# A change to a kernel

A Trainium2 kernel in raw Bass. Each change is traced through the code before it is run; then its result is given, and at the end why.

## The inputs

From the reference program:

~~~python
D_MODEL = 1024
BATCH = 1
SEQ = 256
DEPTH = 2
CHUNK = 64
N_META = 16
N_MIXERS = 2
EPS = 1e-6
GLA_HEADS = 4
GLA_KEY = D_MODEL // 2
GLA_DK = GLA_KEY // GLA_HEADS
GLA_DV = D_MODEL // GLA_HEADS
GLA_GATE_RANK = 16
GLA_TAU = 16.0
GLA_IN = 2 * GLA_KEY + 2 * D_MODEL
ATT_HEADS = 8
ATT_HEAD_DIM = D_MODEL // ATT_HEADS
KV_LATENT = 256
IDX_HEADS = 8
IDX_DIM = 64
TOPK_MAX = 256
Q_BLOCK = 128
DSA_IN = ATT_HEADS * ATT_HEAD_DIM + KV_LATENT + IDX_HEADS * IDX_DIM + IDX_DIM + IDX_HEADS
REL_BUCKETS = 32
REL_MAX_DIST = 128
D_FF = -(-(8 * D_MODEL) // (3 * 256)) * 256
N_GLA = (DEPTH + 1) // 2
N_DSA = DEPTH // 2
N_A = DEPTH // 2
N_B = DEPTH - N_A
LEFT_CHUNKS = 8
BAND = (LEFT_CHUNKS + 1) * CHUNK
PAD = LEFT_CHUNKS * CHUNK
D_RNN = D_MODEL
LRU_BLOCKS = 8
LRU_BW = D_RNN // LRU_BLOCKS
CONV_W = 4
LRU_C = 8.0
N_HEADS = 16
HEAD_DIM = D_MODEL // N_HEADS
MAX_REL = 2 * CHUNK
MIN_REL = -(CHUNK - 1)
NREL = MAX_REL - MIN_REL + 1
D_FF_2 = 4 * D_MODEL
def setup_inputs(seed=0):
    out = dict(first_inputs(seed))
    for name, value in second_inputs(seed + 1).items():
        if name != "x":
            out[name + "_2"] = value
    return out
def setup_inputs(seed=0):
    import zlib
    import numpy as np
    out = dict(_drawn_inputs(seed))
    spreads = {}
    factors = {'dsa_g_kv': 3.384,
     'a_b_gate_2': 8.0,
     'kv_norm_2': 4.582,
     'k_norm_2': 8.0,
     'b_norm_2': 8.0,
     'b_q_norm_2': 8.0,
     'b_rel_bias_2': 7.367}
    for name, (base, spread) in spreads.items():
        noise = np.random.default_rng([zlib.crc32(name.encode()), seed]).standard_normal(out[name].shape)
        drawn = base * np.exp(spread * noise) if base else spread * noise
        out[name] = __import__('jax').numpy.asarray(drawn.astype(out[name].dtype))
    for name, factor in factors.items():
        out[name] = (out[name] * factor).astype(out[name].dtype)
    return out
~~~

## The kernel

This version passes the check below. Parts that the changes do not touch are left out, as marked.

~~~python
from contextlib import ExitStack
import concourse.bass as bass
import numpy as np
from concourse import mybir
F32 = mybir.dt.float32
F32R = mybir.dt.float32r
BF16 = mybir.dt.bfloat16
ALU = mybir.AluOpType
ACT = mybir.ActivationFunctionType
AX = mybir.AxisListType
P = 128
D = 1024
KD = D // P
META = 16
SEQ = 256
T = META + SEQ
ROW = 320
LAST_ROW_SHIFT = 16
EPS = 1e-6
CHUNK = 64
GLA_HEADS, GLA_DK, GLA_DV, RANK = 4, 128, 256, 16
DV_TILES = GLA_DV // P
FF = 2816
FFT = FF // P
ATT_HEADS = 8
LATENT = 256
IDX_HEADS, IDX_DIM, TOPK = 8, 64, 64
FF2T = 4 * D // P
HEADS2, HD2 = 16, 64
NREL2 = 192
LRU_C = 8.0
# ... lines 32 to 38 stand in the diff
NEG_INADMISSIBLE = -1.0e38
NEG_TAKEN = -3.0e38
MASKED = -1.0e30
TILES = 8
RING = 4
WARM_UP = 14
AHEAD = 3
PHASES = [("a1", 1), ("k", 4), ("v", 8), ("q", 4), ("r", 8), ("gla_out", 8),
          ("ffn0_in", 2 * FFT), ("ffn0_out", 3 * KD),
          ("dsa_c", 3), ("dsa_qidx", 4), ("dsa_q", 4), ("uk", 2), ("uv", 2), ("dsa_q2nd", 4), ("dsa_out", 8),
          ("ffn1_in", 2 * FFT), ("ffn1_out", 3 * KD),
          ("lru_in", 18), ("lru_out", 8), ("mlp0_in", FF2T), ("mlp0_out", 4 * KD),
          ("k2", 8), ("q2", 8), ("v2", 8), ("o2", 8), ("mlp1_in", FF2T), ("mlp1_out", 4 * KD)]
LRU_IN = ["r0", "r1", "r2", "r3", "r4", "r5", "g0", "r6", "r7", "y0", "y1", "g1", "y2", "y3", "y4", "y5", "y6", "y7"]
LRU_BANK = {t: i for i, t in enumerate(t for t in LRU_IN if t[0] != "g")}
FIRST, UNITS = {}, 0
for _name, _n in PHASES:
    FIRST[_name] = UNITS
    UNITS += _n
MT_OF = [("k", 4), ("v", 8), ("q", 4), ("r", 8), ("gla_out", 8), ("ffn0_in", 44), ("ffn0_out", 8),
         ("dsa_c", 3), ("dsa_qidx", 4), ("dsa_q", 4), ("dsa_q2nd", 4), ("dsa_out", 8),
         ("ffn1_in", 44), ("ffn1_out", 8), ("lru_in", 16), ("lru_out", 8),
         ("mlp0_in", 32), ("mlp0_out", 8), ("k2", 8), ("q2", 8), ("o2", 8), ("mlp1_in", 32),
         ("mlp1_out", 8)]
# ... lines 63 to 75 left out
C_ID, C_GSEL, C_HSEL, C_PAIR, C_GBRD = 0, 128, 160, 288, 290
C_HBRD = C_GBRD + 512
NCONST = C_HBRD + 1024
def shape_constants():
    c = np.zeros((P, NCONST), np.float32)
    c[:, C_ID:C_ID + P] = np.eye(P)
    for m in range(KD):
        c[:, C_GSEL + 4 * m + m // 2] = 1.0
        for half in range(2):
            c[64 * half:64 * half + 64, C_HSEL + 16 * m + 2 * m + half] = 1.0
# ... lines 86 to 116 left out
def build(nc, hT, weights, cols, w_a2, bias1_rows, bias2_rows, constants, outT):
    ctx = ExitStack()
    with ctx:
# ... lines 120 to 141 left out
        con = sb("con", [P, NCONST])
# ... lines 143 to 151 left out
        ident = con[:, C_ID:C_ID + P]
# ... lines 153 to 242 left out
        v2 = get("v2", [P, 2, D])
        q2 = get("q2", [P, KD, SEQ])
        sq2 = get("sq2", [P, 4, SEQ])
# ... lines 246 to 248 left out
        hbrd = get("hbrd", [HEADS2, D], F32R)
        rstd_tok = get("rstd_tok", [P, 2])
        k2std = get("k2std", [HEADS2, SEQ])
        k2rs = get("k2rs", [HEADS2, SEQ])
        k2rs_hi = get("k2rs_hi", [HEADS2, SEQ], F32R)
        k2rs_lo = get("k2rs_lo", [HEADS2, SEQ], F32R)
        q2std = get("q2std", [HEADS2, 2, SEQ])
        q2rs = get("q2rs", [P, 2, 2 * HEADS2])
        gkq = get("gkq", [P, 1])
        bias2 = get("bias2", [P, HEADS2, SEQ])
        lg2 = get("lg2", [P, 2, 2, SEQ])
        pe2 = get("pe2", [P, 2, 2, SEQ])
        pn2 = get("pn2", [P, 2, 2, SEQ])
        pt2 = get("pt2", [P, 2, 2 * SEQ])
        nmx2 = get("nmx2", [P, 2 * HEADS2])
        rs2 = get("rs2", [P, 2 * HEADS2])
        ri2 = get("ri2", [P, 2 * HEADS2])
        o2_hi, o2_lo = xq_hi, xq_lo
        stack.close()
        def bank(name):
            return ctx.enter_context(nc.psum_tensor(name, [P, 512], F32))
        acc = [bank(f"acc{b}") for b in range(4)]
        stat = bank("stat")
        pa = [bank("pa0"), bank("pa1")]
# ... lines 273 to 279 stand in the diff
        raw_loaded = [sem(f"raw_loaded{s}") for s in range(RING)]
        hi_ready = sem("hi_ready")
        lo_ready = sem("lo_ready")
        units_used = sem("units_used")
        acc_free = sem("acc_free")
        h_loaded = [sem(f"h_loaded{n}") for n in range(4)]
        in_loaded = sem("in_loaded")
        setup = sem("setup")
        sq_ready = sem("sq_ready")
        sq_added = sem("sq_added")
        xhi_ready = sem("xhi_ready")
        x_ready = sem("x_ready")
        stat_ready = sem("stat_ready")
        std_ready = sem("std_ready")
        rstd_ready = sem("rstd_ready")
        dve_own = sem("dve_own")
        sems = {}
        def s_(name):
            if name not in sems:
                sems[name] = sem(name)
            return sems[name]
        own = [0]
        def own_wait(dve, ins):
            own[0] += 1
# ... lines 304 to 309 left out
        def tile_read(phase, n=0):
            return n + (MT[phase] + 1)
# ... lines 312 to 316 left out
        def _(sp):
# ... lines 318 to 327 left out
            sp.dma_start(con[:, :], constants).then_inc(in_loaded, 16)
# ... lines 329 to 347 left out
            for quarter in range(4):
                n = slice(2 * quarter, 2 * quarter + 2)
                sp.wait_ge(acc_free, tile_read("mlp1_out", 2 * quarter + 1))
# ... lines 351 to 353 left out
        def _(pool):
# ... lines 355 to 389 left out
            pool.wait_ge(units_used, FIRST["dsa_c"])
            pool.dma_start(bias1[:, :, :], bias1_rows)\
                .then_inc(s_("bias1_loaded"), 16)
            for t in range(2 * ATT_HEADS):
                hd, qt = t // 2, t % 2
                off, n = (P, T - P) if qt == 0 else (0, T)
                if t == 0:
                    pool.wait_ge(s_("bias1_loaded"), 16)
                if t < 2:
                    pool.wait_ge(s_("mask1_ready"), t + 1)
                if t >= 2:
                    pool.wait_ge(s_("logits1"), t - 1)
                pool.tensor_tensor(bm1[:, qt, 0:n], bias1[:, hd, off:off + n], mask1[:, qt, 0:n], ALU.add)\
                    .then_inc(s_("bm1_ready"), 1)
            for norm in ("ffn1", "final"):
                add_squares(norm, xt)
            for half in range(2):
                q = slice(4 * half, 4 * half + 4)
                pool.wait_ge(s_("gate_read"), 4 * half + 4)
                pool.wait_ge(s_("conv_ready"), 4 * half + 4)
                pool.tensor_tensor(b_s[:, q, :], gsig[:, q, SEQ:2 * SEQ], xc[:, q, :], ALU.mult).then_inc(s_("ix"), 1)
            for norm in ("mlp0", "att2"):
                add_squares(norm, xt)
# ... lines 413 to 419 stand in the diff
            for k in range(HEADS2):
                n = SEQ if k % 2 else P
                pool.wait_ge(s_("ri2_ready"), k + 1)
                if k >= 2:
                    pool.wait_ge(s_("ptr2"), k - 1)
                scale = ri2[:, 2 * k:2 * k + 2].rearrange("p (g a) -> p g a", a=1).to_broadcast([P, 2, n])
                pool.tensor_tensor(pn2[:, k % 2, :, 0:n], pe2[:, k % 2, :, 0:n], scale, ALU.mult)\
                    .then_inc(s_("norm2"), 1)
            add_squares("mlp1", xt)
        @block.scalar
        def _(act):
            def split_hi(u, slot, turns):
                act.wait_ge(raw_loaded[slot], 16 * (turns + 1))
                if not (isinstance(u, int) and u < RING):
                    act.wait_ge(units_used, u - RING + 1)
                nc.scalar.copy(w_hi[:, slot, :], w_raw[:, slot, :]).then_inc(hi_ready, 1)
            def ahead(phase, k, stride=0, i=0):
                b = FIRST[phase] + k + AHEAD
                if stride == 0:
                    if b < UNITS:
                        split_hi(b, b % RING, b // RING)
                else:
                    split_hi(b + stride * i, b % RING, b // RING + (stride // RING) * i)
# ... lines 443 to 447 left out
            def root(norm, tok):
                act.wait_ge(stat_ready, NORM[norm] + 1)
                nc.scalar.activation(std[:, tok], stat[:, 0:tok.stop - tok.start], ACT.Sqrt, bias=eps[:, 0:1], scale=1.0 / D)\
                    .then_inc(std_ready, 1)
            def residual(phase, kunits, gain, tok, hi=x_hi):
                for n in range(KD):
                    for k in range(kunits):
                        ahead(phase, kunits * n + k)
                    act.wait_ge(acc_free, tile_read(phase, n))
# ... lines 457 to 508 left out
            def silu_r(k):
                act.wait_ge(acc_free, tile_read("r", k))
# ... lines 511 to 524 left out
            nc.scalar.activation(o_std[:, :], stat[0:GLA_HEADS, 0:T], ACT.Sqrt, bias=eps[0:GLA_HEADS, 0:1],
# ... lines 526 to 533 left out
            def gated_mlp(layer, tok):
# ... lines 535 to 545 left out
                def silu(n, p):
                    act.wait_ge(acc_free, tile_read(ph, 2 * n))
# ... lines 548 to 572 left out
            for n in range(2):
                act.wait_ge(acc_free, tile_read("dsa_c", n))
# ... lines 575 to 578 left out
            nc.scalar.activation(std[:, :], stat[:, 0:T], ACT.Sqrt, bias=eps[:, 0:1], scale=1.0 / LATENT)\
# ... lines 580 to 585 left out
            def index_relu(t):
# ... lines 587 to 590 left out
                nc.scalar.activation(relu_s[:, t % 4, 0:n], pa[t % 2][:, 0:n], ACT.Relu, scale=IDX_DIM ** -0.5)\
# ... lines 592 to 654 left out
            nc.scalar.activation(std[:, xt], pa[0][:, 0:SEQ], ACT.Sqrt, bias=eps[:, 3:4], scale=1.0 / D)\
                .then_inc(s_("std_lru"), 1)
            act.wait_ge(stat_ready, NORM["final"] + 1)
            nc.scalar.activation(std_final[:, xt], stat[:, 0:SEQ], ACT.Sqrt, bias=eps[:, 0:1], scale=1.0 / D)\
                .then_inc(std_ready, 1)
            def first_tap(n):
                act.wait_ge(acc_free, tile_read("lru_in", LRU_BANK[f"r{n}"]))
# ... lines 662 to 686 left out
            def gelu(first, stop):
                act.wait_ge(acc_free, tile_read("lru_in", LRU_BANK[f"y{stop - 1}"]))
# ... lines 689 to 738 left out
            for pair in range(4):
                split_lru(26 + pair) if pair < 3 else None
                for n in (2 * pair, 2 * pair + 1):
                    act.wait_ge(acc_free, tile_read("lru_out", n))
                    make_x("mlp_norm0", n, xt, xs_hi)
                    square(n, xt)
            def relu_mlp(layer, norm):
                base = FF2T * layer
                ph = f"mlp{layer}_in"
                def lead(n, j):
                    act.wait_ge(s_("y2_ready"), n + (base + 1))
                    nc.scalar.copy(m_hi[:, bass.ds(n, 1), :], y2_s[:, j % 2:j % 2 + 1, :])\
                        .then_inc(s_("m_hi_ready"), 1)
                def step(i, j):
                    ahead(ph, j, 4, i)
                    if j or not isinstance(i, int):
                        lead(4 * i + (j - 1), j - 1)
                    else:
                        root(norm, xt)
                    act.wait_ge(acc_free, tile_read(ph, 4 * i + j))
                    nc.scalar.activation(y2_s[:, j % 2, :], y_s[:, j % 2, :], ACT.Square).then_inc(s_("y2_ready"), 1)
                for j in range(4):
                    step(0, j)
                with act.Fori(1, FF2T // 4) as i:
                    for j in range(4):
                        step(i, j)
                lead(FF2T - 1, 3)
            relu_mlp(0, "mlp0")
            residual("mlp0_out", 4, "kv_norm", xt, xs_hi)
            def square2(i, src):
# ... lines 769 to 774 stand in the diff
                ahead("k2", m)
                if m == 0:
                    root("att2", xt)
                nc.scalar.activation(xq_hi[:, m, :], h[:, m, xt], ACT.Copy, scale=col("b_norm", m))\
                    .then_inc(s_("xq_hi_ready"), 1)
                act.wait_ge(acc_free, tile_read("k2", m))
                square2(m, k2[:, m, :])
                if m == 0:
                    nc.scalar.copy(hsel[:, :], con[:, C_HSEL:C_HSEL + P]).then_inc(s_("hsel_ready"), 1)
                if m == 5:
                    nc.scalar.copy(hbrd[:, :], con[0:HEADS2, C_HBRD:C_HBRD + D]).then_inc(s_("hbrd_ready"), 1)
            def query_root(half):
                act.wait_ge(s_("q2ss_ready"), half + 1)
                nc.scalar.activation(q2std[:, half, :], query_bank[half][0:HEADS2, 0:SEQ], ACT.Sqrt,
                                     bias=eps[0:HEADS2, 1:2]).then_inc(s_("q2std_ready"), 1)
            def query_unit(m):
                ahead("q2", m)
                if m == 1:
                    act.wait_ge(s_("k2rs_ready"), 1)
                    nc.scalar.copy(k2rs_hi[:, :], k2rs[:, :]).then_inc(s_("k2rs_hi_ready"), 1)
                if m == 6:
                    query_root(0)
                act.wait_ge(acc_free, tile_read("q2", m))
                square2(KD + m, q2[:, m, :])
                if m == 0:
                    act.wait_ge(s_("k2ss_ready"), 1)
                    nc.scalar.activation(k2std[:, :], stat[0:HEADS2, 0:SEQ], ACT.Sqrt, bias=eps[0:HEADS2, 0:1],
                                         scale=1.0 / HD2).then_inc(s_("k2std_ready"), 1)
            def attention_step(t):
                if 3 <= t < HEADS2 + 3:
                    k = t - 3
                    act.wait_ge(s_("ptr2"), k + 1)
                    if k >= 2:
                        act.wait_ge(s_("pv2"), k - 1)
                    c = 2 * SEQ if k % 2 else 2 * P
                    nc.scalar.copy(pt2[:, k % 2, 0:c], pt[:, 0:c]).then_inc(s_("pt2_ready"), 1)
                if t < HEADS2:
                    n = SEQ if t % 2 else P
                    act.wait_ge(s_("max2"), t + 1)
                    if t >= 2:
                        act.wait_ge(s_("norm2"), t - 1)
                    for g in range(2):
                        ins = nc.scalar.activation(pe2[:, t % 2, g, 0:n], lg2[:, t % 2, g, 0:n], ACT.Exp,
                                                   bias=nmx2[:, 2 * t + g:2 * t + g + 1],
                                                   accum_out=rs2[:, 2 * t + g:2 * t + g + 1])
                    ins.then_inc(s_("exp2"), 1)
                if t >= 5 and t % 2:
                    m = (t - 5) // 2
                    act.wait_ge(s_("pv2"), 2 * m + 2)
                    nc.scalar.copy(o2_hi[:, m, :], acc[2 + m % 2][:, 0:SEQ]).then_inc(s_("o2_hi_ready"), 1)
            def evict_values(k):
                dims = slice(k // 2 * SEQ, (k // 2 + 1) * SEQ)
                act.wait_ge(units_used, FIRST["v2"] + k + 1)
                act.wait_ge(s_("rstd_turned"), 1)
                for b in range(2):
                    nc.scalar.activation(v2[:, b, dims], acc[0][:, b * SEQ:(b + 1) * SEQ], ACT.Copy,
                                         scale=rstd_tok[:, b:b + 1]).then_inc(s_("v2_copied"), 1)
# ... lines 832 to 849 stand in the diff
            relu_mlp(1, "mlp1")
            for k in range(4 * KD):
                ahead("mlp1_out", k)
        @block.tensor
        def _(pe):
            def unit(u, slot, out, xh, xl, tok, first, last, ntiles=TILES, k0=0, gate=None):
                pe.wait_ge(lo_ready, u + 1)
                for n in range(ntiles):
                    if gate is not None:
                        pe.wait_ge(gate[0], gate[1] + k0 + n + 1)
                    wh = w_hi[:, slot, n * P:(n + 1) * P]
                    wl = w_lo[:, slot, n * P:(n + 1) * P]
                    k = k0 + n
                    nc.tensor.matmul(out, wh, xh[:, k, tok], start=first and n == 0, stop=False)
                    nc.tensor.matmul(out, wh, xl[:, k, tok], start=False, stop=False)
                    ins = nc.tensor.matmul(out, wl, xh[:, k, tok], start=False, stop=last and n == ntiles - 1)
                return ins.then_inc(units_used, 1)
            def four(phase, k, mt, stride, i, xh, xl, tok, gate=None, kunits=1, ktail=TILES, norm=None, norm_at=0):
                n = tok.stop - tok.start
                for j in range(4):
                    m = mt + j + (4 * i if stride else 0)
                    if not (isinstance(m, int) and m < 4):
                        pe.wait_ge(acc_free, m - 3)
# ... lines 873 to 879 left out
            def sum_squares(norm, tok):
                if norm == "final":
                    pe.wait_ge(s_("sqg_added"), KD - 1)
                    nc.tensor.matmul(pa[0][:, 0:SEQ], ones[:, :], sqg_sum[:, tok], start=True, stop=True)\
                        .then_inc(s_("sumg_ready"), 1)
                pe.wait_ge(sq_added, (KD - 1) * (NORM[norm] + 1))
                nc.tensor.matmul(stat[:, 0:tok.stop - tok.start], ones[:, :], sqsum[:, tok], start=True, stop=True)\
# ... lines 887 to 893 left out
            def keep_warm(out, count):
                for _ in range(count):
                    nc.tensor.matmul(out[:, 0:P], ones[:, :], ones[:, :], start=True, stop=True)
            keep_warm(pt, WARM_UP)
            for n in range(TILES):
# ... lines 899 to 905 left out
                nc.tensor.matmul(pa[0][:, 0:T], wh, x_hi[:, n, allt], start=(n == 0), stop=False)
                nc.tensor.matmul(pa[0][:, 0:T], wh, x_lo[:, n, allt], start=False, stop=False)
                ins = nc.tensor.matmul(pa[0][:, 0:T], wl, x_hi[:, n, allt], start=False, stop=(n == TILES - 1))
            ins.then_inc(units_used, 1)
            four("k", 0, 0, 0, 0, x_hi, x_lo, allt, norm=("mix0", allt), norm_at=1)
            for k in range(8):
                u = FIRST["v"] + k
                pe.wait_ge(acc_free, MT["v"] + k - 3)
# ... lines 914 to 920 left out
            def project_r(k):
                pe.wait_ge(acc_free, tile_read("r", k - 2) if k >= 2 else tile_read("q", k))
                u = FIRST["r"] + k
                unit(u, u % RING, acc[k % 2][:, 0:T], x_hi, x_lo, allt, True, True)
            def to_tokens(i):
                lo, hi = TOKEN_TILES[i]
                for part, (src, first, out) in enumerate([(v_T, 0, pa[0]), (k_T, 0, pt), (v_T, 4, stat)]):
# ... lines 928 to 956 left out
            for k in range(4):
                u = FIRST["q"] + k
                pe.wait_ge(acc_free, MT["q"] + k - 3)
# ... lines 960 to 964 left out
            pe.wait_ge(acc_free, tile_read("q", 3))
# ... lines 966 to 984 left out
            for g in range(GLA_HEADS):
                ins = nc.tensor.matmul(stat[0:GLA_HEADS, 0:T], con[:, C_GSEL + 8 * g:C_GSEL + 8 * g + 4],
# ... lines 987 to 991 left out
            for g in range(GLA_HEADS):
                nc.tensor.matmul(spread_bank[g][:, 0:T], con[0:4, C_GBRD + P * g:C_GBRD + P * (g + 1)], o_rs[:, :],
# ... lines 994 to 1004 left out
            for j in range(3):
                u = FIRST["dsa_c"] + j
                pe.wait_ge(acc_free, MT["dsa_c"] + j - 3)
# ... lines 1008 to 1011 left out
            for n in range(2):
                pe.wait_ge(s_("csq_ready"), n + 1)
                ins = nc.tensor.matmul(stat[:, 0:T], ones[:, :], c_sq[:, n, :], start=(n == 0), stop=(n == 1))
            ins.then_inc(s_("css_ready"), 1)
            for j in range(4):
                u = FIRST["dsa_qidx"] + j
                pe.wait_ge(acc_free, MT["dsa_c"] + min(j, 2) + 1)
                unit(u, u % RING, acc[j][:, 0:SEQ], x_hi, x_lo, xt, True, True)
            for qt in range(2):
                ins = nc.tensor.transpose(pt[:, qt * IDX_HEADS:(qt + 1) * IDX_HEADS],
                                          widx_T[64:64 + IDX_HEADS, qt * P:(qt + 1) * P],
                                          con[64:64 + IDX_HEADS, C_ID + 64:C_ID + 64 + IDX_HEADS])
            ins.then_inc(s_("widx_psum"), 1)
            def project_query(m):
                if m < 4:
                    u, out = FIRST["dsa_q"] + m, acc[m]
                    pe.wait_ge(acc_free, MT["dsa_q"] + m - 3)
# ... lines 1029 to 1032 left out
            def index_scores(t):
# ... lines 1034 to 1040 left out
                nc.tensor.matmul(pa[t % 2][:, 0:n], qidx[p0:p0 + IDX_DIM, hd // 2, qt * P:(qt + 1) * P],
# ... lines 1042 to 1047 left out
            for i in range(8):
# ... lines 1049 to 1052 left out
                if k == 0:
                    pe.wait_ge(acc_free, MT["dsa_q"] + j + 1)
# ... lines 1055 to 1088 left out
            def scores1(t):
# ... lines 1090 to 1095 left out
                nc.tensor.matmul(pa[qt][:, 0:n], q1[:, hd, qt * P:(qt + 1) * P], kh[:, hd, 0:n],
# ... lines 1097 to 1111 left out
            def values1(t):
                hd, qt = t // 2, t % 2
                pe.wait_ge(s_("pt1_ready"), t + 1)
                if t == 0:
                    pe.wait_ge(acc_free, MT["dsa_q2nd"] + 4)
# ... lines 1117 to 1139 left out
            for e, item in enumerate(LRU_IN):
                u, k = FIRST["lru_in"] + e, int(item[1])
                if item[0] != "g":
                    b = LRU_BANK[item]
                    pe.wait_ge(acc_free, MT["lru_in"] + b - 3)
# ... lines 1145 to 1172 left out
            for k in range(4):
                u = FIRST["lru_out"] + k
                pe.wait_ge(lo_ready, u + 1)
                pe.wait_ge(s_("lr_ready"), k + 1)
                for m in range(KD):
                    if k == 0 and m % 2 == 0:
                        pe.wait_ge(acc_free, tile_read("lru_in", LRU_BANK["y4"] + m // 2))
                    ins = out_products(u, u % RING, m, m, k, k == 0, False)
                ins.then_inc(units_used, 1)
            for pair in range(4):
                u = FIRST["lru_out"] + 4 + pair
                pe.wait_ge(lo_ready, u + 1)
                for j in range(TILES):
                    k, m = 4 + j // 2, 2 * pair + j % 2
                    pe.wait_ge(s_("lr_ready"), k + 1)
                    ins = out_products(u, u % RING, j, m, k, False, j == TILES - 1)
                ins.then_inc(units_used, 1)
            def relu_mlp(layer, norm):
                ph = f"mlp{layer}_in"
                four(ph, 0, MT[ph], 4, 0, xs_hi, xs_lo, xt, (x_ready, 8 * XN[norm]), norm=(norm, xt))
                with pe.Fori(1, FF2T // 4) as i:
                    four(ph, 0, MT[ph], 4, i, xs_hi, xs_lo, xt)
                residual(f"mlp{layer}_out", m_hi, m_lo, st, 4, TILES, (s_("m_ready"), FF2T * layer))
            relu_mlp(0, "mlp0")
            def head_squares(i):
# ... lines 1198 to 1203 stand in the diff
                nc.tensor.matmul(out[0:HEADS2, 0:SEQ], sel, sq2_hi[:, i % 4, :], start=m == start, stop=False)
                nc.tensor.matmul(out[0:HEADS2, 0:SEQ], sel, sq2_lo[:, i % 4, :], start=False, stop=m == stop)                    .then_inc(s_("sq2_added"), 1)
            def spread_key_scale(m):
                if m >= 2:
                    pe.wait_ge(s_("k2n_ready"), m - 1)
                sel = hbrd[:, P * m:P * (m + 1)]
                if m == 0:
                    pe.wait_ge(s_("hbrd_ready"), 1)
                nc.tensor.matmul(pa[m % 2][:, 0:SEQ], sel, k2rs_hi[:, :], start=True, stop=False)
                nc.tensor.matmul(pa[m % 2][:, 0:SEQ], sel, k2rs_lo[:, :], start=False, stop=True)\
                    .then_inc(s_("k2rs_spread"), 1)
            for m in range(KD):
                u = FIRST["k2"] + m
                pe.wait_ge(acc_free, MT["k2"] + m - 3)
                unit(u, u % RING, acc[m % 4][:, 0:SEQ], xs_hi, xs_lo, xt, True, True,
                     gate=(x_ready, 8 * XN["att2"]) if m == 0 else None)
                if m == 0:
                    sum_squares("att2", xt)
                if m >= 3:
                    head_squares(m - 3)
                if m == 5:
                    for b in range(2):
                        ins = nc.tensor.transpose(pt[:, b * P:(b + 1) * P], rstd[:, META + b * P:META + (b + 1) * P],
                                                  ident)
                    ins.then_inc(s_("rstd_psum"), 1)
            def value_unit(k):
                u = FIRST["v2"] + k
                pe.wait_ge(lo_ready, u + 1)
                if k == 0:
                    pe.wait_ge(acc_free, tile_read("q2", 4))
                elif k % 2 == 0:
                    pe.wait_ge(s_("v2_copied"), k)
                for c in range(4):
                    n = 4 * (k % 2) + c
                    wh = w_hi[:, u % RING, 2 * c * P:2 * (c + 1) * P]
                    wl = w_lo[:, u % RING, 2 * c * P:2 * (c + 1) * P]
                    for b in range(2):
                        keys = slice(META + b * P, META + (b + 1) * P)
                        out = acc[0][:, b * SEQ:(b + 1) * SEQ]
                        nc.tensor.matmul(out, xs_hi[:, n, keys], wh, start=(n == 0 and b == 0), stop=False)
                        nc.tensor.matmul(out, xs_lo[:, n, keys], wh, start=False, stop=False)
                        ins = nc.tensor.matmul(out, xs_hi[:, n, keys], wl, start=False,
                                               stop=(n == KD - 1 and b == 1))
                ins.then_inc(units_used, 1)
            def scores2(t):
                m, qt = t // 2, t % 2
# ... lines 1250 to 1259 stand in the diff
                    nc.tensor.matmul(score2_bank[t][g][:, 0:n],
                                     q2[HD2 * g:HD2 * (g + 1), m, qt * P:(qt + 1) * P],
                                     k2[HD2 * g:HD2 * (g + 1), m, 0:n], start=True, stop=True).then_inc(s_("qk2"), 1)
            def transpose2(t):
                blocks = 2 if t % 2 else 1
                pe.wait_ge(s_("norm2"), t + 1)
                if t:
                    pe.wait_ge(s_("pt2_ready"), t)
                else:
                    pe.wait_ge(s_("q2rs_ready"), 1)
                for g in range(2):
                    for b in range(blocks):
                        c = (g * blocks + b) * P
                        ins = nc.tensor.transpose(pt[:, c:c + P], pn2[:, t % 2, g, b * P:(b + 1) * P], ident)
                ins.then_inc(s_("ptr2"), 1)
            def values2(t):
                m, qt = t // 2, t % 2
                blocks = qt + 1
                pe.wait_ge(s_("pt2_ready"), t + 1)
                pe.wait_ge(s_("v2_copied"), m // 2 * 2 + 2)
                if m >= 2 and qt == 0:
                    pe.wait_ge(s_("o2_ready"), m - 1)
                for g in range(2):
                    hd = 2 * m + g
                    for b in range(blocks):
                        c = (g * blocks + b) * P
                        ins = nc.tensor.matmul(acc[2 + m % 2][HD2 * g:HD2 * (g + 1), qt * P:(qt + 1) * P],
                                               v2[:, b, hd * HD2:(hd + 1) * HD2], pt2[:, qt, c:c + P],
                                               start=(b == 0), stop=(b == blocks - 1))
                ins.then_inc(s_("pv2"), 1)
            def attention_step(t):
                if t < HEADS2:
                    scores2(t)
                if 3 <= t < HEADS2 + 3:
                    transpose2(t - 3)
                if t >= 4:
                    values2(t - 4)
            def turn_query_roots(half):
                pe.wait_ge(s_("q2std_ready"), half + 1)
                for b in range(2):
                    ins = nc.tensor.transpose(query_bank[half][:, b * HEADS2:(b + 1) * HEADS2],
                                              q2std[:, half, b * P:(b + 1) * P], con[0:HEADS2, C_ID:C_ID + HEADS2])
                ins.then_inc(s_("q2std_turned"), 1)
            for m in range(KD):
                u = FIRST["q2"] + m
                pe.wait_ge(acc_free, MT["q2"] + m - 3)
                unit(u, u % RING, acc[m % 4][:, 0:SEQ], xq_hi, xq_lo, st, True, True,
                     gate=(s_("xq_ready"), 0) if m == 0 else None)
                if m == 0:
                    for i in (5, 6, 7):
                        head_squares(i)
                    pe.wait_ge(s_("sq2_added"), KD)
                    pe.nop().then_inc(s_("k2ss_ready"), 1)
                if m == 2:
                    pe.wait_ge(s_("rstd_turned"), 1)
                if m == 6:
                    pe.wait_ge(s_("k2std_ready"), 1)
                if m >= 2:
                    head_squares(KD + m - 2)
                if m == 2:
                    pe.wait_ge(s_("k2rs_lo_ready"), 1)
                if 2 <= m < 6:
                    spread_key_scale(2 * m - 4)
                    spread_key_scale(2 * m - 3)
                if m == 5:
                    pe.wait_ge(s_("sq2_added"), KD + 4)
# ... lines 1326 to 1334 stand in the diff
                    head_squares(2 * KD - 2)
                    head_squares(2 * KD - 1)
                    pe.wait_ge(s_("sq2_added"), 2 * KD)
                    pe.nop().then_inc(s_("q2ss_ready"), 1)
                if k == 1:
                    turn_query_roots(1)
                for _ in range(STEPS_AFTER_VALUES[k]):
                    attention_step(t)
                    t += 1
            def output_pair(n):
                pe.wait_ge(s_("o2_ready"), n + 1)
                if n == 0:
                    pe.wait_ge(s_("v2_copied"), KD)
                    pe.wait_ge(lo_ready, FIRST["o2"] + 2)
                for j in range(2):
                    u = FIRST["o2"] + j
                    out = acc[0][:, j * SEQ:(j + 1) * SEQ]
                    wh = w_hi[:, u % RING, n * P:(n + 1) * P]
                    wl = w_lo[:, u % RING, n * P:(n + 1) * P]
                    nc.tensor.matmul(out, wh, o2_hi[:, n, :], start=(n == 0 and j == 0), stop=False)
                    nc.tensor.matmul(out, wh, o2_lo[:, n, :], start=False, stop=False)
                    ins = nc.tensor.matmul(out, wl, o2_hi[:, n, :], start=False, stop=(n == KD - 1 and j == 1))
                    if n == KD - 1:
                        ins.then_inc(units_used, 1)
            for n in OUT_AFTER_STEP[HEADS2 - 1]:
                output_pair(n)
            for t in range(HEADS2, HEADS2 + 4):
                attention_step(t)
# ... lines 1363 to 1367 left out
            for j in range(4):
                u = FIRST["o2"] + 4 + j
                pe.wait_ge(acc_free, MT["o2"] + max(j + 1, 2))
# ... lines 1371 to 1373 left out
        def _(dve):
# ... lines 1375 to 1379 left out
            def ahead(phase, k, stride=0, i=0):
                b = FIRST[phase] + k + AHEAD
                if stride == 0:
                    if b < UNITS:
                        split_lo(b, b % RING)
                else:
                    split_lo(b + stride * i, b % RING)
# ... lines 1387 to 1389 left out
            def scaled(out, bank_ap, tok):
                return V.tensor_tensor(out, bank_ap, rstd[:, tok], ALU.mult).then_inc(acc_free, 1)
# ... lines 1392 to 1400 left out
            def residual(phase, kunits, gain, norm, tok, hi=x_hi, lo=x_lo):
                n_tok = tok.stop - tok.start
                for n in range(KD):
# ... lines 1404 to 1406 left out
                    V.tensor_tensor(h[:, n, tok], h[:, n, tok], acc[n % 4][:, 0:n_tok], ALU.add).then_inc(acc_free, 1)
# ... lines 1408 to 1445 left out
            V.tensor_tensor(a1_T[:, :], pa[0][0:RANK, 0:T], rstd[0:RANK, :], ALU.mult).then_inc(s_("a1_ready"), 1)
# ... lines 1447 to 1481 left out
            def copy_tokens(i):
                n = TOKEN_TILES[i][1] - TOKEN_TILES[i][0]
                for part, (to, first, bank_) in enumerate([(v_tok, 0, pa[0]), (k_tok, 0, pt), (v_tok, 512, stat)]):
# ... lines 1485 to 1552 left out
            def gated_mlp(layer, tok):
# ... lines 1554 to 1561 left out
                def turn(i):
                    for j in range(4):
# ... lines 1564 to 1572 left out
                        else:
# ... lines 1574 to 1576 left out
                            dve.wait_ge(acc_free, tile_read(ph, 4 * i + j))
# ... lines 1578 to 1592 left out
            for k in range(3):
# ... lines 1594 to 1596 left out
                else:
                    V.tensor_tensor(kidx[0:IDX_DIM, :], acc[k][0:IDX_DIM, 0:T], rstd[0:IDX_DIM, :], ALU.mult)\
                        .then_inc(s_("kidx_ready"), 1)
                    V.tensor_tensor(widx_T[64:64 + IDX_HEADS, :], acc[k][64:64 + IDX_HEADS, META:T],
                                    rstd[64:64 + IDX_HEADS, xt], ALU.mult).then_inc(acc_free, 1)
# ... lines 1602 to 1680 left out
            for t in range(2 * ATT_HEADS + 1):
                if t < 2 * ATT_HEADS:
# ... lines 1683 to 1688 left out
                    V.scalar_tensor_tensor(out=lg1[:, qt, 0:n], in0=pa[qt][:, 0:n], scalar=float(P) ** -0.5,
# ... lines 1690 to 1734 left out
            def tap(k, n):
                if k == 1:
                    dve.wait_ge(acc_free, tile_read("lru_in", LRU_BANK[f"r{n}"]))
# ... lines 1738 to 1869 left out
            for pair in range(4):
                unit_done("lru_out", 4 + pair)
                for n in (2 * pair, 2 * pair + 1):
                    V.tensor_tensor(h[:, n, xt], h[:, n, xt], acc[pair][:, n % 2 * SEQ:(n % 2 + 1) * SEQ], ALU.add)\
                        .then_inc(acc_free, 1)
# ... lines 1875 to 1878 left out
            def relu_mlp(layer, norm):
# ... lines 1880 to 1885 left out
                def turn(i):
                    for j in range(4):
                        unit_done(ph, j, 4, i)
                        V.scalar_tensor_tensor(out=y_s[:, j % 2, :], in0=acc[j][:, 0:SEQ], scalar=0.0, in1=rstd[:, xt],
                                               op0=ALU.max, op1=ALU.mult).then_inc(acc_free, 1)
# ... lines 1891 to 1918 left out
            def scale_key(m):
                dve.wait_ge(s_("k2rs_spread"), m + 1)
                V.scalar_tensor_tensor(out=k2[:, m, :], in0=k2[:, m, :], scalar=gkq[:, 0:1], in1=pa[m % 2][:, 0:SEQ],
                                       op0=ALU.mult, op1=ALU.mult).then_inc(s_("k2n_ready"), 1)
            def query_unit(m):
# ... lines 1924 to 1926 left out
                unit_done("q2", m)
                scaled(q2[:, m, :], acc[m % 4][:, 0:SEQ], xt)
# ... lines 1929 to 1935 left out
                ahead("q2", m)
            def query_scale(half):
                dve.wait_ge(s_("q2std_turned"), half + 1)
                V.reciprocal(q2rs[:, half, :], query_bank[half][:, 0:2 * HEADS2]).then_inc(s_("q2rs_ready"), 1)
                dve.wait_ge(s_("q2rs_ready"), half + 1)
# ... lines 1941 to 1944 left out
            def attention_step(t):
                if t < HEADS2:
                    m, qt = t // 2, t % 2
                    n = SEQ if qt else P
                    off = SEQ - n
                    dve.wait_ge(s_("qk2"), 2 * t + 2)
                    if t >= 2:
                        dve.wait_ge(s_("exp2"), t - 1)
                    for g in range(2):
                        hd = 2 * m + g
                        ins = V.scalar_tensor_tensor(out=lg2[:, qt, g, 0:n], in0=score2_bank[t][g][:, 0:n],
                                                     scalar=q2rs[:, m // 4, qt * HEADS2 + hd:qt * HEADS2 + hd + 1],
                                                     in1=bias2[:, hd, off:off + n], op0=ALU.mult, op1=ALU.add)
                    ins.then_inc(s_("logits2"), 1)
                if 1 <= t <= HEADS2:
                    k = t - 1
                    dve.wait_ge(s_("exp2"), k + 1)
                    V.reciprocal(ri2[:, 2 * k:2 * k + 2], rs2[:, 2 * k:2 * k + 2]).then_inc(s_("ri2_ready"), 1)
                if t < HEADS2:
                    dve.wait_ge(s_("logits2"), t + 1)
                    V.tensor_reduce(nmx2[:, 2 * t:2 * t + 2], lg2[:, qt, :, 0:n], AX.X, ALU.max, negate=True)\
                        .then_inc(s_("max2"), 1)
                if t >= 6 and t % 2 == 0:
                    trail_heads((t - 6) // 2)
            t = 0
            for m in range(KD):
                query_unit(m)
# ... lines 1972 to 1980 stand in the diff
                    query_scale(1)
                for _ in range(STEPS_AFTER_VALUES[k]):
                    attention_step(t)
                    t += 1
            for t in range(t, HEADS2 + 5):
                attention_step(t)
            for m in range(KD):
                unit_done("o2", max(m, 1))
                src = acc[0][:, m * SEQ:(m + 1) * SEQ] if m < 2 else acc[m % 4][:, 0:SEQ]
                V.tensor_tensor(h[:, m, xt], h[:, m, xt], src, ALU.add).then_inc(acc_free, 1)
                ahead("o2", m)
                make_x_lo("mlp_norm1", m, xt, XN["mlp1"], xs_hi, xs_lo)
            relu_mlp(1, "mlp1")
            for n in range(KD):
                for k in range(4):
                    ahead("mlp1_out", 4 * n + k)
                unit_done("mlp1_out", 4 * n + 3)
                last = V.tensor_tensor(h[:, n, xt], h[:, n, xt], acc[n % 4][:, 0:SEQ], ALU.add).then_inc(acc_free, 1)
def pack(w):
    k, m = w.shape
    return w.reshape(k // P, P, m // P, P).transpose(2, 0, 1, 3)
def units(tiles):
    n = tiles.shape[0] // TILES
    return tiles.reshape(n, TILES, P, P).transpose(0, 2, 1, 3).reshape(n, P, TILES * P)
def weight_stream(inp):
    out = np.zeros((UNITS, P, TILES * P), np.float32)
    def put(phase, tiles):
        flat = tiles.reshape(-1, P, P)
        u = units(flat)
        out[FIRST[phase]:FIRST[phase] + len(u)] = u
# ... lines 2011 to 2051 left out
    put("v2", pack(inp["w_kv_2"])[KD:].reshape(4, 2, 2, 4, P, P).transpose(0, 2, 3, 1, 4, 5))
    put("q2", pack(inp["b_w_q_2"][0]))
# ... lines 2054 to 2108 left out
~~~

## The check

Each version is built for the chip and then run in the instruction-level simulator with its race detector on. The run must end, and the outputs must be finite and agree with the reference within bounds. A version can fail by a data race, a semaphore race, a deadlock, NaN or inf, wrong values, a read of memory that it has not written, or a refusal by the build. The simulator fills memory that was never written with NaN and refuses most reads of bytes that still belong to an earlier tile.

## Change 1, to the kernel above

~~~diff
--- before.py
+++ after.py
@@ -32,7 +32,8 @@
 CHUNKS = [(0, META)] + [(META + CHUNK * c, META + CHUNK * (c + 1)) for c in range(SEQ // CHUNK)]
 TOKEN_TILES = [(0, META), (META, META + P), (META + P, T)]
 CHUNK_TILE = [(0, 0), (1, 0), (1, CHUNK), (2, 0), (2, CHUNK)]
-STEPS_AFTER_VALUES = [1, 1, 2, 2, 2, 2, 2, 2]
+STEPS_AFTER_VALUES = [0, 2, 2, 2, 3, 2, 3, 2]
+LATE_SQUARES = 2 * KD - 2
 SPLIT_AFTER_STEP = [3, 6]
 OUT_AFTER_STEP = {15: (0,), 16: (1, 2), 17: (3, 4), 18: (5,), 19: (6, 7)}
 LINE1 = 400
@@ -273,7 +274,7 @@
         pt = bank("pt")
         spread_bank = [pa[0], pt, acc[2], acc[3]]
         gate_bank = [pa[0], pa[1], pt, stat]
-        score2_bank = [[pa[0], pa[1]] if t < 4 or t % 2 == 0 else [stat, acc[1]] for t in range(HEADS2)]
+        score2_bank = [[pa[0], pa[1]] if t % 2 == 0 else [stat, acc[1]] for t in range(HEADS2)]
         query_bank = [pt, stat]
         trans1 = [pt, stat]
         state_bank = [[acc[2], acc[3]], [pa[0], pa[1]], [pt, stat], [pa[0], pa[1]], [pt, stat]]
@@ -413,7 +414,7 @@
             pool.wait_ge(units_used, FIRST["k2"])
             pool.dma_start(bias2[:, :, :], bias2_rows)\
                 .then_inc(s_("bias2_loaded"), 16)
-            for i in range(2 * KD):
+            for i in range(LATE_SQUARES):
                 pool.wait_ge(s_("sq2_hi_ready"), i + 1)
                 pool.tensor_tensor(sq2_lo[:, i % 4, :], sq2[:, i % 4, :], sq2_hi[:, i % 4, :].bitcast(F32),
                                    ALU.subtract).then_inc(s_("sq2_lo_ready"), 1)
@@ -769,6 +770,8 @@
                 if i >= 4:
                     act.wait_ge(s_("sq2_added"), i - 3)
                 nc.scalar.activation(sq2[:, i % 4, :], src, ACT.Square).then_inc(s_("sq2_ready"), 1)
+                if i >= LATE_SQUARES:
+                    return
                 act.wait_ge(s_("sq2_ready"), i + 1)
                 nc.scalar.copy(sq2_hi[:, i % 4, :], sq2[:, i % 4, :]).then_inc(s_("sq2_hi_ready"), 1)
             for m in range(KD):
@@ -832,18 +835,18 @@
             t = 0
             for m in range(KD):
                 query_unit(m)
-                if m >= 6:
-                    attention_step(t)
-                    t += 1
             for k in range(KD):
-                ahead("v2", k)
                 if k == 1:
                     query_root(1)
+                if STEPS_AFTER_VALUES[k] == 0:
+                    ahead("v2", k)
+                if k % 2:
+                    evict_values(k)
                 for step in range(STEPS_AFTER_VALUES[k]):
                     attention_step(t)
                     t += 1
-                    if k % 2 and step == 0:
-                        evict_values(k)
+                    if step == 0:
+                        ahead("v2", k)
             for t in range(t, HEADS2 + 5):
                 attention_step(t)
             residual("o2", 1, "mlp_norm1", xt, xs_hi)
@@ -1198,6 +1201,11 @@
                 m = i % KD
                 out, start, stop = (stat, 0, KD - 1) if i < KD else (pt, 0, 3) if m < 4 else (stat, 4, KD - 1)
                 sel = hsel[:, 16 * m:16 * m + 16]
+                if i >= LATE_SQUARES:
+                    pe.wait_ge(s_("sq2_ready"), i + 1)
+                    nc.tensor.matmul(out[0:HEADS2, 0:SEQ], con[:, C_HSEL + 16 * m:C_HSEL + 16 * m + 16], sq2[:, i % 4, :],
+                                     start=False, stop=m == stop).then_inc(s_("sq2_added"), 1)
+                    return
                 if i == 0:
                     pe.wait_ge(s_("hsel_ready"), 1)
                 pe.wait_ge(s_("sq2_lo_ready"), i + 1)
@@ -1250,10 +1258,11 @@
                 n = SEQ if qt else P
                 if t == 0:
                     pe.wait_ge(s_("k2n_ready"), KD)
-                if t == 5:
+                if t == 1:
                     pe.wait_ge(s_("q2rs_ready"), 2)
+                    pe.wait_ge(acc_free, tile_read("q2", 5))
                 elif t:
-                    pe.wait_ge(s_("logits2"), t if t < 5 else t - 1)
+                    pe.wait_ge(s_("logits2"), t - 1)
                 if t % 2 == 0:
                     pe.wait_ge(acc_free, tile_read("q2", m))
                 for g in range(2):
@@ -1326,9 +1335,7 @@
                     pe.nop().then_inc(s_("q2ss_ready"), 1)
                 if m == 6:
                     turn_query_roots(0)
-                if m >= 6:
-                    attention_step(m - 6)
-            t = 2
+            t = 0
             for k in range(KD):
                 value_unit(k)
                 if k == 0:
@@ -1972,9 +1979,6 @@
                 if m == 6:
                     query_scale(0)
                     dve.wait_ge(s_("bias2_loaded"), 16)
-                if m >= 6:
-                    attention_step(t)
-                    t += 1
             for k in range(KD):
                 ahead("v2", k)
                 if k == 1:
~~~

### Trace

1. The diff, hunk by hunk.
   - Constants: `STEPS_AFTER_VALUES` becomes `[0, 2, 2, 2, 3, 2, 3, 2]`; `LATE_SQUARES = 14` is new.
   - `score2_bank`: t = 1 and t = 3 move from pa0/pa1 to stat/acc[1].
   - GpSimd: the low-half loop for `sq2_lo` runs 14 times, not 16; semaphores `sq2_hi_ready`, `sq2_lo_ready`.
   - ScalarE `square2`: for i = 14, 15 it returns after `sq2_ready`.
   - ScalarE loop: two attention steps leave the q2 loop; `ahead("v2", k)` moves from the head of each k to after its first attention step (or into the zero-step branch); `evict_values` moves ahead of the steps.
   - TensorE `head_squares`: i = 14, 15 become one matmul on `con` and `sq2`.
   - TensorE `scores2`: the waits for t = 1 to 5 change.
   - TensorE and VectorE loops: the steps in the q2 loop are dropped; TensorE starts at t = 0.

2. Step counts. The old list sums to 14, plus two steps at m = 6 and 7, which gives 16. The new list sums to 0+2+2+2+3+2+3+2 = 16. All three engines run the same list, so t reaches `HEADS2` = 16 on each. The counts agree.

3. Late squares. Does any wait expect 16 increments that now stop at 14? GpSimd waits on `sq2_hi_ready` up to 14, and ScalarE supplies 14. TensorE waits on `sq2_lo_ready` up to 14 through `i + 1` with i ≤ 13. For i = 14 it waits `sq2_ready >= 15`, which `square2` increments on every i. `sq2_added` still gets one increment per i, so `pe.wait_ge(s_("sq2_added"), 2 * KD)` reaches 16. Both operands are F32 from SBUF: `con` is `[P, NCONST]` F32 and its columns C_HSEL + 16m..+16 are written by `shape_constants` for every m. The output is stat with `start=False`, after m = 4 opened the group there. This place is sound.

4. New banks at t = 1. Do the stat or acc[1] writes collide with an older reader? stat holds half 1 of the query sums, then the turned roots, which VectorE reads in `V.reciprocal(q2rs[:, half, :], query_bank[half]...)`. That increments `q2rs_ready`, and t = 1 waits for 2. acc[1] was last written by q2 unit 5, and `pe.wait_ge(acc_free, tile_read("q2", 5))` waits for its reader. For t = 3, `logits2 >= 2` means VectorE step 1 has read the banks. For t = 2, pa0/pa1 need step 0, and `logits2 >= 1` covers it. No bank conflict remains here.

5. Eviction order. `evict_values(1)` waits `units_used >= FIRST["v2"] + 2`, so TensorE must finish `value_unit(1)`. TensorE reaches it after `value_unit(0)`, `head_squares(14)`, `head_squares(15)` and the nop on `q2ss_ready`; no attention step stands in between, because `STEPS_AFTER_VALUES[0]` is 0. Its weights are unit v2+1, split high by ScalarE's `ahead("q2", 6)` (6 + 3 = 9 = v2+1) and low by VectorE's `ahead("q2", 6)`. So `evict_values(1)` completes.

6. The moved `ahead("v2", k)`. Each engine's `ahead` handles unit `FIRST[phase] + k + AHEAD`, with AHEAD = 3. q2 has 8 units and v2 follows it in `PHASES`.
   - ScalarE `ahead("q2", 7)` makes v2+2.
   - ScalarE at k = 0 runs the zero-step branch, `ahead("v2", 0)`, which makes v2+3.
   - ScalarE at k = 1 runs `query_root(1)`, then `evict_values(1)`, then `attention_step(0)`, and only after that, under `if step == 0`, `ahead("v2", 1)`, which makes v2+4.

   VectorE's loop in the last hunk is unchanged at its head: `for k in range(KD): ahead("v2", k)`, `if k == 1: query_scale(1)`, then the steps. At k = 0 it makes the low half of v2+3. At k = 1 it first calls `split_lo` for v2+4.

7. Does VectorE's `split_lo` of v2+4 have to follow ScalarE's `split_hi` of v2+4? The body of `split_lo` is left out. The printed lines show `split_hi` writing `w_hi[:, slot, :]` and incrementing `hi_ready`, while TensorE waits `lo_ready >= u + 1` before reading both `w_hi` and `w_lo` of the unit, with no `hi_ready` wait of its own in `unit` or `value_unit`. So `lo_ready` must imply that the high half is there. The low half is the remainder left by that high half, so the order hi then lo is needed by data as well. In the passing version that order costs nothing: ScalarE ran `ahead("v2", k)` before the steps of k.

8. Trace of k = 1 with the values. Neither ScalarE nor VectorE has run an attention step before it, since the m ≥ 6 calls are gone and k = 0 has zero steps. So `max2`, `logits2` and `exp2` are all 0.
   - ScalarE: `query_root(1)` passes once `q2ss_ready` is 2, `evict_values(1)` passes, and `attention_step(0)` reaches `act.wait_ge(s_("max2"), t + 1)`, that is `max2 >= 1`. `hi_ready` stands at v2+4 units complete, counting units 0 to v2+3.
   - VectorE: after `ahead("v2", 0)` it stands in `ahead("v2", 1)`, waiting for unit v2+4's high half, `hi_ready` = FIRST["v2"] + 5. It issues in order, so neither `query_scale(1)` nor `attention_step(0)` has been issued.
   - `max2` is incremented only by VectorE's `V.tensor_reduce(nmx2...)` inside `attention_step`.

   ScalarE waits for VectorE's step 0; VectorE waits for ScalarE's `ahead("v2", 1)`, which lies behind step 0 in ScalarE's stream. The Trainium skill's PSUM page says ScalarE and VectorE queues are strict FIFO, so neither can step past its wait.

9. Can another engine release either wait? `hi_ready` is incremented in `split_hi` on ScalarE alone among the printed lines, and the weight DMA only raises `raw_loaded`. TensorE issues `turn_query_roots(1)` and `scores2(0)`, then stops in `scores2(1)` at `q2rs_ready >= 2`, which needs `query_scale(1)`. GpSimd waits for `ri2_ready >= 1`. All four engines stand still.

10. Weighing. The late squares, banks and eviction waits hold. The cycle between `max2` and `hi_ready` at k = 1 does not depend on timing and arises before any output is stored. No earlier fault was found on the way. It rests on the order in step 7, which the consumers' waits force although `split_lo` itself is left out. The forecast is a hang: ScalarE and VectorE wait on each other for ever.

Verdict before the run: it deadlocks (chance of passing: 5 in 100).

### Result

The version deadlocked.

~~~text
DeadlockException: Deadlock detected!
simulate(): machine quiescent with 13 timeline(s) still parked — deadlock:
  Core 0: DVE waits for ACT, ACT waits for DVE.
  The program has branches, so an instruction said to be still to come may never run.
  Core 0: DVE is stuck at I-11936 (TensorTensor, kernel.py:1385): hi_ready (Sem104) is 306 and must be >= 307. ACT I-2032 (TensorCopy, kernel.py:436) would add 1, but comes 3 instructions after I-2028, where ACT is stuck; 51 more instructions would add to it.
  Core 0: ACT is stuck at I-2028 (Activation, kernel.py:820): max2 (Sem212) is 0 and must be >= 1. DVE I-11944 (TensorReduce, kernel.py:1972) would add 1, but comes 5 instructions after I-11936, where DVE is stuck; 15 more instructions would add to it.
  Core 0: PE is stuck at I-8479 (EventSemaphore, just before kernel.py:1269): q2rs_ready (Sem243) is 1 
~~~

## Trying a fix

Steps 8 and 9 found it: `hi_ready`, 306 against VectorE's 307, and `max2`, 0 against ScalarE's 1, form the cycle; TensorE's `q2rs_ready` wait, where the message is cut, follows. Moving VectorE's `ahead("v2", k)` behind its first step matches ScalarE's new order and keeps the change.

~~~diff
--- before.py
+++ after.py
@@ -1981,10 +1981,13 @@
                     dve.wait_ge(s_("bias2_loaded"), 16)
             for k in range(KD):
-                ahead("v2", k)
                 if k == 1:
                     query_scale(1)
-                for _ in range(STEPS_AFTER_VALUES[k]):
+                if STEPS_AFTER_VALUES[k] == 0:
+                    ahead("v2", k)
+                for step in range(STEPS_AFTER_VALUES[k]):
                     attention_step(t)
                     t += 1
+                    if step == 0:
+                        ahead("v2", k)
             for t in range(t, HEADS2 + 5):
                 attention_step(t)
~~~

VectorE now issues `query_scale(1)` and step 0 before it needs unit v2+4, so `max2` reaches 1 and ScalarE goes on to that unit's high half. The new risk is late low halves, but `ahead("v2", k)` serves unit v2+k+3, three value units on, and each unit is still split once. Reuse of a slot stays behind `hi_ready`. A race in left-out lines that the hang hid remains possible, but the printed bank waits hold. Chance of passing: 87 in 100.

The patched version passed the check.

The pass confirms that VectorE's later `ahead("v2", k)` breaks the cycle; the patched version was not run on a chip. It cures the fault without undoing the change, and gives up the low-half split ahead of each k's first step. In the forecast, "three value units on" holds up to k = 4; from k = 5 the units belong to `o2`. Its claim on slot reuse rests on `split_lo`, whose body is left out.

## Why change 1 failed

The deciding rule, from the code and the message: each engine meets its own stream's waits in order, so two streams must not each place what the other waits for behind their own wait. The old kernel was protected because ScalarE ran `ahead("v2", k)` before the steps of k. A chip would hang too (not run): the Trainium skill's PSUM page states strict FIFO queues for ScalarE and VectorE.

The trace in hindsight. Steps 6 to 8 decided it and hold: the moved ScalarE `ahead` against VectorE's unmoved one. Step 7 rested on `split_lo`, whose body is left out; the message settles that it waits on `hi_ready`. The trace named no second fault; the patched version's pass agrees with its closing of the late squares, the banks and the eviction order.

To carry over. When a prefetch call moves past a step that waits on another engine, check the paired call on that engine: a producer's split behind a consumer's result, with the consumer's split ahead of that result, closes a cycle.
